# A change to a kernel

A Trainium2 kernel in Tile. Each change is traced through the code before it is run; then its result is given, and at the end why.

## The inputs

From the reference program:

~~~python
D_MODEL = 1024
BATCH = 1
SEQ = 2048
DEPTH = 2
N_A_LAYERS = DEPTH // 2
N_B_LAYERS = DEPTH - N_A_LAYERS
SSM_EXPAND = 2
D_INNER = SSM_EXPAND * D_MODEL
SSM_HEAD_DIM = 64
SSM_HEADS = D_INNER // SSM_HEAD_DIM
SSM_GROUPS = 4
SSM_STATE = 128
CONV_WIDTH = 4
CHUNK = 256
CONV_DIM = D_INNER + 2 * SSM_GROUPS * SSM_STATE
SSM_IN_DIM = D_INNER + CONV_DIM + SSM_HEADS
MLA_HEADS = 16
QK_NOPE = 64
QK_ROPE = 32
V_HEAD = 64
Q_LORA = 384
KV_LORA = 256
ROPE_BASE = 10000.0
Q_BLOCK = 128
MLA_IN_DIM = Q_LORA + MLA_HEADS * V_HEAD
EPS = 1e-6
kernel_name = "yoco_mamba2_mla_hybrid"
~~~

The reference program's inputs, by name, type and shape:

~~~text
x: float32 [1, 2048, 1024]
positions: int32 [1, 2048]
g_pre: float32 [2, 1024]
ssm_w_in: float32 [1, 1024, 5152]
ssm_conv_w: float32 [1, 4, 3072]
ssm_conv_b: float32 [1, 3072]
ssm_dt_bias: float32 [1, 32]
ssm_A_log: float32 [1, 32]
ssm_D: float32 [1, 32]
ssm_g_out: float32 [1, 2048]
ssm_w_out: float32 [1, 2048, 1024]
kv_g_in: float32 [1024]
kv_w_down: float32 [1024, 288]
kv_g_latent: float32 [256]
kv_w_up: float32 [256, 2048]
mla_w_in: float32 [1, 1024, 1408]
mla_g_q: float32 [1, 384]
mla_w_uq: float32 [1, 384, 1536]
mla_w_out: float32 [1, 1024, 1024]
g_final: float32 [1024]
~~~

## The kernel

This version passes the check below. Parts that the changes do not touch are left out, as marked.

~~~python
from contextlib import ExitStack, nullcontext
from itertools import zip_longest
import numpy as np
import concourse.bass as bass
import concourse.tile as tile
from concourse import mybir
from concourse._compat import with_exitstack
F32 = mybir.dt.float32
F32R = mybir.dt.float32r
BF16 = mybir.dt.bfloat16
F16 = mybir.dt.float16
I32 = mybir.dt.int32
AF = mybir.ActivationFunctionType
ALU = mybir.AluOpType
AX = mybir.AxisListType
PSUM = bass.MemoryType.PSUM
DRAM = bass.MemoryType.DRAM
P = 128
T = 2048
D = 1024
DI = 2048
G = 4
H = 32
NH = 16
EPS = 1e-6
TB = 512
NB = T // TB
KD = D // P
NEG = -1.0e30
WRAW = 5
WSP = 5
AHEAD = 10
UPS = (0, 1, 2, 3, 6, 4, 5)
SZ = 4
EV0 = ['big', 'Xp', 'big', 'Sp', 'wsp']
EV1 = ['big', 'yT', 'Xp', 'big', 'Sp']
HELD = 3
READY = 6
ROOM = 1600, 500, 250
TURN = 3
MSCALE = 64.0
LN16 = 2.772588722239781
MAGIC = 12582912.0
XSCALE = 1024.0
CSCALE = 2048.0
TINY = 2.0 ** -100
TWO_PI = 6.283185307179586
PI_LO = 3.1415925
INV = [
    1.0, 0.5623413324356079, 0.3162277638912201, 0.17782793939113617,
    0.10000000149011612, 0.05623413249850273, 0.03162277489900589, 0.017782794311642647,
    0.009999999776482582, 0.005623413249850273, 0.003162277629598975, 0.0017782794311642647,
    0.0010000000474974513, 0.000562341301701963, 0.0003162277571391314, 0.00017782794020604342,
]
PACKED = (("ident", P), ("triu", P), ("mask", P), ("g0", KD), ("go", 16), ("cw", 96), ("cb", 24),
          ("g1", KD), ("gk", KD), ("gkl", 2), ("gqs", 3), ("inv", 1),
          ("dtb", H), ("ea", H), ("Dsk", H))
PACK = sum(n for _, n in PACKED)
C1, C2, C3 = 6.28125, 1.93500518798828125e-3, 3.01991598196e-7
class Net:
    def __init__(self, tc, a):
        self.tc, self.nc, self.a = tc, tc.nc, a
        self.n = 0
        self.late = ["y", "Xd", "st0", "st1", "y", "Xd", "st2", "st3"]
    def name(self, s):
        self.n += 1
        return f"{s}_{self.n}"
    def t(self, pool, tag, shape, dt=F32, bufs=None):
        return pool.tile(shape, dt, name=self.name(tag), tag=tag, bufs=bufs)
    def mm3(self, out, l_hi, l_lo, r_hi, r_lo, start, stop):
        mm = self.nc.tensor.matmul
        mm(out, l_hi, r_hi, start=start, stop=False)
        mm(out, l_hi, r_lo, start=False, stop=False)
        mm(out, l_lo, r_hi, start=False, stop=stop)
    def sweep(self, nk, banks, weights, product, evacuate):
        ni, w = len(banks), {}
        order = [(k, i) for i in range(ni) for k in (0, 1)]
        order += [(k, i) for k in range(2, nk - 2) for i in range(ni)]
        order += [(k, i) for i in range(ni) for k in (nk - 2, nk - 1)]
        for n, (k, i) in enumerate(order):
            if k not in w:
                w[k] = weights(k)
# ... lines 83 to 87 left out
    def split(self, hi, lo, src, scale=None):
        nc = self.nc
        if scale is None:
            nc.scalar.activation(hi, src, AF.Copy)
            nc.vector.tensor_tensor(lo, src, hi.bitcast(F32), ALU.subtract)
        else:
            nc.scalar.activation(hi, src, AF.Copy, scale=scale)
            nc.vector.scalar_tensor_tensor(lo, src, scale, hi.bitcast(F32), ALU.mult, ALU.subtract)
    def pair16(self, hi, lo, src, scale=1.0):
        self.nc.scalar.activation(hi, src, AF.Copy, scale=scale)
        self.nc.vector.scalar_tensor_tensor(lo, src, scale, hi, ALU.mult, ALU.subtract)
    def kept(self, d, k, made, last):
        if k not in made:
            with self.tc.high_priority(AHEAD):
                c = min(2, last - k)
                u = self.t(self.wp, "wsp", [P, c, 2, d.shape[3]], F16, bufs=WSP)
                self.nc.sync.dma_start(u, d[k:k + c].rearrange("k p s c -> p k s c"))
            for j in range(c):
                made[k + j] = u[:, j, 0], u[:, j, 1]
        return made[k]
    def kept_late(self, d):
        with self.tc.high_priority(AHEAD):
            tag = self.late[0]
            self.late = self.late[1:] + self.late[:1]
            u = self.t(self.sp, tag, [P, 2, TB], F16, bufs=1 if tag[:2] == "st" else 2)
            self.nc.sync.dma_start(u, d)
        return u[:, 0], u[:, 1]
    def powers(self, ss, n, up, down):
        v = self.nc.vector
        ps = self.t(self.pp, "tr", [P, TB], bufs=4)
        self.nc.tensor.matmul(ps[:, :n], self.ones, ss, start=True, stop=True)
        x = self.t(self.sm, "pwx", [P, 4])[:, :n]
        v.tensor_scalar(x, ps[:, :n], 1e-30, None, ALU.max)
        e, f = (self.t(self.sm, f"pw{i}", [P, 4], I32)[:, :n] for i in range(2))
        v.tensor_scalar(e, x.bitcast(I32), 23, None, ALU.logical_shift_right)
# ... lines 123 to 128 left out
    def w_in(self, kind, g, k):
        w = self.a["ssm_w_in"][k * P:(k + 1) * P]
        if kind == 0:
            return w[:, DI + DI:DI + DI + 1024].rearrange("p (n q c) -> p n q c", n=2, q=G)[:, :, g, :]
        c0 = (2 - kind) * DI + g * 512
        return w[:, c0:c0 + 512]
    def scan(self, g, kinds, place, hold=False, early=0):
        nc = self.nc
        ss = self.t(self.sm, "ss", [P, 3, 4], bufs=2)
        todo = [(kind, i, 4 if kind == 0 else 2) for kind in kinds for i in range(2 if kind == 0 else 4)]
        def fetch(kind, i, per):
            x, n = place(kind), D // per
            for j in range(per):
                d = x[:, j * n:(j + 1) * n]
                nc.sync.dma_start(d.rearrange("p (n c) -> p n c", n=2) if kind == 0 else d,
                                  self.w_in(kind, g, per * i + j))
                if hold:
                    self.held[kind, g, per * i + j] = d
            return x
        ready = []
        for m, (kind, i, per) in enumerate(todo):
            while len(ready) < min(m + 1 + early, len(todo)):
                ready.append(fetch(*todo[len(ready)]))
            junk = self.t(self.sp, "yt", [P, D], BF16, bufs=2)
            nc.scalar.activation(junk, ready[m], AF.Square, accum_out=ss[:, kind, i:i + 1])
            if i == KD // per - 1:
                if kind == 0:
# ... lines 156 to 165 left out
    def settle(self):
        for d, u in self.owed:
            self.nc.sync.dma_start(d, u)
        self.owed = []
    def wpair(self, b, kind, g, k, w):
        if k in w:
            return w.pop(k)
        nc, n = self.nc, 256 if kind == 0 else 512
        with self.tc.high_priority(AHEAD):
            u = self.t(self.wp, "wsp", [P, 2, 2, n], F16, bufs=WSP)
            d = self.wi_d[kind][g, k // 2]
            if b == 0:
                raws = []
                for j in range(2):
                    raw = self.held.pop((kind, g, k + j), None)
                    if raw is None:
                        raw = self.t(self.wp, "wraw", [P, TB], bufs=WRAW)[:, :n]
                        nc.sync.dma_start(raw.rearrange("p (n c) -> p n c", n=2) if kind == 0 else raw,
                                          self.w_in(kind, g, k + j))
                    raws.append(raw)
                self.settle()
                for j, raw in enumerate(raws):
                    self.pair16(u[:, j, 0], u[:, j, 1], raw, self.up[:, g, kind:kind + 1])
                self.owed.append((d, u))
            else:
                self.settle()
# ... lines 192 to 194 left out
    def rsqrt(self, pool, ms, n):
# ... lines 196 to 202 left out
        for _ in range(3):
# ... lines 204 to 210 left out
        return y
    def rows_rms(self, tiles, junk, width):
        nc = self.nc
        ms = self.t(self.sm, "ms", [P, 4])
        for i, (x, j) in enumerate(zip(tiles, junk)):
            nc.scalar.activation(j, x, AF.Square, scale=float(width) ** -0.5,
                                 accum_out=ms[:, i:i + 1])
        return self.rsqrt(self.sm, ms[:, :len(tiles)], len(tiles))
    def transposed(self, tiles, k, tag="tr"):
        ps = self.t(self.pp, tag, [P, TB], bufs=4)
        for i, x in enumerate(tiles):
            self.nc.tensor.transpose(ps[:, i * P:(i + 1) * P], x[:, k * P:(k + 1) * P], self.ident)
        return ps
    def constants(self, cp):
        nc, a = self.nc, self.a
        self.pack = cp.tile([P, PACK], F32, name="pack")
        self.idb = cp.tile([P, P], BF16, name="idb")
        self.mk = cp.tile([P, P], BF16, name="mk")
        at = 0
        for name, n in PACKED:
            setattr(self, name, self.pack[:, at:at + n])
            at += n
    def layer_constants(self, cp):
# ... lines 234 to 238 left out
        self.ones_r = cp.tile([P, P], F32R, name="ones")
        self.ones = self.ones_r.bitcast(F32)
        nc.vector.memset(self.ones, 1.0)
        self.halo = cp.tile([P, 24, 3], F32, name="halo")
        nc.vector.memset(self.halo, 0.0)
        self.halfpi = cp.tile([P, 1], F32, name="halfpi")
        nc.vector.memset(self.halfpi, TWO_PI / 4)
        self.wdt = cp.tile([P, KD, 2, H], F16, name="wdt")
        self.up, self.down = (cp.tile([P, G, 3], F32, name=n) for n in ("up", "down"))
        self.half = cp.tile([P, G], F32, name="half")
        self.xdown = cp.tile([P, 1], F32, name="xdown")
        self.gou, self.wod = (cp.tile([P, n], F32, name=m) for m, n in (("gou", 16), ("wod", G)))
        self.ku = cp.tile([P, 1], F32, name="ku")
        self.gains = cp.tile([P, 2 * KD + 2 + 3 + 2], F32, name="gains")
        at = 0
# ... lines 254 to 256 left out
        self.mdown = cp.tile([P, 5], F32, name="mdown")
        self.kdown, self.qdown, self.ddown, self.gdown, self.ghalf = (self.mdown[:, i:i + 1] for i in range(5))
        self.dtdown = cp.tile([P, 1], F32, name="dtdown")
        ss = self.t(self.sm, "ss", [P, 3, 4], bufs=2)[:, 0, :2]
        junk = self.t(self.sp, "yt", [P, D], BF16, bufs=2)
# ... lines 262 to 275 left out
    def layers(self):
        with ExitStack() as ctx:
            tc = self.tc
            early = ExitStack()
            self.hh = early.enter_context(tc.tile_pool(name="hh", bufs=8, side="right"))
            self.wp = ctx.enter_context(tc.tile_pool(name="wp", bufs=4))
            self.sp = ctx.enter_context(tc.tile_pool(name="sp", bufs=2))
            cp = ctx.enter_context(tc.tile_pool(name="fc", bufs=1))
            self.fd = ctx.enter_context(tc.tile_pool(name="fd", bufs=2, space=DRAM))
            self.mamba(cp)
            self.mla(early)
# ... lines 287 to 289 left out
        self.xn, self.xT, self.dtv, self.conv, self.sz, self.yT, self.rr, self.hs = {}, {}, {}, {}, {}, {}, {}, {}
# ... lines 291 to 293 left out
        self.held, self.owed = {}, []
        first = [self.t(self.sp, "big", [P, D], bufs=2) for _ in range(2)]
        first += [self.t(self.hh, "hs", [P, D], bufs=4) for _ in range(4)]
        first += [self.t(self.sp, "yT", [P, D], bufs=4) for _ in range(4)]
        def later(kind):
            return self.t(self.hh, "hx", [P, D], bufs=4)
        def together(*parts):
            for group in zip_longest(*parts):
                yield
        def beneath(part, *others):
            for _ in part:
                for other in others:
                    next(other, None)
                yield
        def behind(part, n):
            for _ in range(n):
                yield
            yield from part
# ... lines 312 to 318 left out
        def thinned(part, n):
            for m, _ in enumerate(part):
                yield
                if m % n == n - 1:
                    yield
# ... lines 324 to 364 left out
    def second_weights(self):
# ... lines 366 to 368 left out
        def make(todo):
            raws = []
            for m, (src, gain, d) in enumerate(todo):
# ... lines 372 to 381 left out
                yield
        def rows(w, k, c0, n):
            return w[k * P:(k + 1) * P, c0:c0 + n]
        w_in = a["mla_w_in"]
# ... lines 386 to 435 left out
    def second_powers(self):
        nc, v, a = self.nc, self.nc.vector, self.a
        ss, first = self.t(self.sm, "hs", [P, 53], bufs=1), (0, 4, 13, 21, 45)
        def rows(w, k, c0, n):
            return w[k * P:(k + 1) * P, c0:c0 + n]
        pieces = [(rows(a["kv_w_up"], k, c * TB, TB), self.gkl[:, k:k + 1], ((0, 0, TB),))
# ... lines 442 to 448 left out
        at, raws = list(first), []
# ... lines 450 to 470 left out
        ps = self.t(self.pp, "tr", [P, TB], bufs=4)
# ... lines 472 to 482 left out
        for gain, made, i in ((self.gkl, self.gklu, 0), (self.gqs, self.gqu, 1), (self.gk, self.gku, 2),
                              (self.g1, self.g1u, 3)):
# ... lines 485 to 505 left out
    def prep(self, b, gain=None, tag="tr", each=4):
        xs = self.xn.pop(b)
        self.xT[b] = []
        for k in range(KD):
            ps = self.transposed(xs, k, tag)
            u = self.t(self.xq, "xT", [P, 2, TB], F16, bufs=8)
            self.pair16(u[:, 0, :], u[:, 1, :], ps, XSCALE if gain is None else gain[:, k:k + 1])
            self.xT[b].append(u)
            if k % each == each - 1:
                yield
    def xbc(self, b, g):
        nc, xT = self.nc, self.xT[b]
        outs = []
        for kind, chans, tag, bufs in ((0, [16 + g, 20 + g], "BC", 4), (1, [4 * g + j for j in range(4)], "xs", 8)):
            banks, made = [self.t(self.pp, "mm", [P, TB], bufs=4) for _ in chans], {}
            def weights(k):
                return self.wpair(b, kind, g, k, made)
            def product(bank, k, i, w, start, stop):
                s = slice(i * P, (i + 1) * P)
                self.mm3(bank, w[0][:, s], w[1][:, s], xT[k][:, 0, :], xT[k][:, 1, :], start, stop)
            def evacuate(bank, i):
                ch = chans[i]
                raw = self.t(self.sp, "craw", [P, TB + 3], bufs=3)
# ... lines 529 to 542 left out
    def zgate(self, b, g):
        nc, xT = self.nc, self.xT[b]
        banks, out, made = [self.t(self.pp, "mm", [P, TB], bufs=4) for _ in range(4)], [], {}
        def weights(k):
            return self.wpair(b, 2, g, k, made)
        def product(bank, k, i, w, start, stop):
            s = slice(i * P, (i + 1) * P)
            self.mm3(bank, xT[k][:, 0, s], xT[k][:, 1, s], *w, start, stop)
        def evacuate(bank, i):
            sz = self.t(self.sp, "sz", [P, TB], bufs=SZ)
            nc.scalar.activation(sz, bank, AF.Tanh, scale=self.half[:, g:g + 1])
            nc.vector.scalar_tensor_tensor(sz, sz, 1.0, bank, ALU.add, ALU.mult)
            out.append(sz)
        yield from self.sweep(KD, banks, weights, product, evacuate)
        self.sz[b, g] = out
    def rows_out(self, g, n, j):
        r0 = g * 512 + j * P
        return self.a["ssm_w_out"][r0:r0 + P, n * TB:(n + 1) * TB]
    def out_power(self, g):
# ... lines 562 to 576 left out
        yield
    def w_out(self, b, g, n, j, made):
        if j in made:
            return made.pop(j)
# ... lines 581 to 603 left out
    def outp(self, b, g):
# ... lines 605 to 610 left out
        for n in range(2):
            banks = [self.t(self.pp, "mm", [P, TB], bufs=4) for _ in range(4)]
            made = {}
            def weights(j):
                return self.w_out(b, g, n, j, made)
            def product(bank, j, i, w, start, stop):
                self.mm3(bank, yT[i][:, 0, j, :], yT[i][:, 1, j, :], *w, start, stop)
            def evacuate(bank, i):
                hv = hs[i][:, n * 512:(n + 1) * 512]
                nc.vector.scalar_tensor_tensor(hv, bank, rr[:, i:i + 1], hv, ALU.mult, ALU.add)
# ... lines 621 to 624 left out
    def steps(self, b):
        nc, v, xT = self.nc, self.nc.vector, self.xT[b]
        ps = self.t(self.pp, "tr", [P, TB], bufs=4)
# ... lines 628 to 634 left out
        ps = self.t(self.pp, "tr", [P, TB], bufs=4)
# ... lines 636 to 640 left out
        def tmp(tag):
            return self.t(self.sp, tag, [P, P])
        def b4(x):
            return x.unsqueeze(1).to_broadcast([P, 4, H])
        def v4(x):
            return x.rearrange("p (c h) -> p c h", c=4)
# ... lines 647 to 649 left out
        nc.scalar.activation(e, e, AF.Exp, scale=-1.0)
# ... lines 651 to 662 left out
        ps = self.t(self.pp, "tr", [P, TB], bufs=4)
# ... lines 664 to 668 left out
        nc.scalar.activation(ecum, cum, AF.Exp, scale=-1.0)
        nc.scalar.activation(dec, ps[:, P:2 * P], AF.Exp, scale=-1.0)
        v.tensor_tensor(wend, ps[:, P:2 * P], cum, ALU.subtract)
        nc.scalar.activation(wend, wend, AF.Exp, scale=-1.0)
        v.tensor_tensor(wend, wend, dt, ALU.mult)
        v.tensor_copy(cT, ps[:, 2 * P:3 * P])
        d = self.fd.tile([P, P], F32, name=self.name("cumT"), tag="cumT")
# ... lines 676 to 678 left out
    def ssd(self, b, g):
# ... lines 680 to 685 left out
        def v8(x):
            return x.rearrange("p (h d) -> p h d", h=8)
        def pair(tag, n, bufs):
            return self.t(self.sp, tag, [P, 2, n], F32R, bufs=bufs)
        def halves(u, x):
            act(u[:, 0], x, AF.Copy)
            nc.gpsimd.tensor_tensor(u[:, 1], x, u[:, 0].bitcast(F32), ALU.subtract)
            return u
        def turn(y):
            ps = self.t(self.pp, "tr", [P, TB], bufs=4)
            for j in range(4):
                nc.tensor.transpose(ps[:, j * P:(j + 1) * P], y[:, j * P:(j + 1) * P], self.ident)
            u = self.t(self.sp, "yT", [P, 2, 4, P], F16 if b else F32R, bufs=4)
            (self.pair16 if b else self.split)(u[:, 0], u[:, 1], ps.rearrange("p (j t) -> p j t", j=4))
            self.yT[b, g].append(u)
# ... lines 701 to 703 left out
        for c in range(4):
            s = slice(c * P, (c + 1) * P)
            h0 = c * H + g * 8
            def heads(x):
                return x[:, h0:h0 + 8].unsqueeze(2).to_broadcast([P, 8, 64])
            first = b == 0 and c == 0
            last = b == NB - 1 and c == 3
            def between():
                pi = self.t(self.pp, "tr", [P, TB], bufs=4)
                self.mm3(pi, Ct[:, 0], Ct[:, 1], old[:, 0], old[:, 1], True, True)
                t = self.t(self.sp, "yt", [P, TB], bufs=2)
                v.tensor_tensor(v8(t), v8(pi), heads(ecum), ALU.mult)
                return t
            E = self.t(self.sp, "big", [P, D], bufs=2).rearrange("p (h t) -> p h t", h=8)
# ... lines 718 to 726 left out
            CB = self.t(self.sp, "CB", [P, P], bufs=2)
# ... lines 728 to 802 left out
    def ev(self, dt=F32R):
        self.evs = self.evs[1:] + self.evs[:1]
        tag = self.evs[0]
        if tag == "wsp":
            return self.t(self.wp, tag, [P, 2, TB], dt, bufs=WSP)
        bufs = {"big": 2, "yT": 4}.get(tag, 1)
        return self.t(self.sp, tag, [P, 2, TB], dt, bufs=bufs)
    def mla(self, early):
        def go(part, n=99):
            for _ in range(n):
                if next(part, self) is self:
                    break
        for b in range(NB):
# ... lines 816 to 847 left out
            go(after)
            self.xT.pop(NB + b)
            if b == NB - 2:
                early.close()
                self.open_heads()
    def rope_tables(self, b):
# ... lines 854 to 862 left out
        for c in (C1, C2, C3):
            v.scalar_tensor_tensor(ang, k, -c, ang, ALU.mult, ALU.add)
        v.tensor_scalar(ang, ang, PI_LO, -PI_LO, ALU.min, ALU.max)
        cos = self.t(self.sp, "sz", [P, TB], bufs=4)
        v.scalar_tensor_tensor(cos, ang, -1.0, ang, ALU.mult, ALU.max)
        nc.scalar.activation(cos, cos, AF.Sin, scale=-1.0, bias=self.halfpi)
        nc.scalar.activation(ang, ang, AF.Sin)
        return cos, ang
    def rope(self, p1, p2, cos, sin, d1, d2, n, t0, scale=1.0):
        nc, v = self.nc, self.nc.vector
        for pa, fa, pb, fb, op, d in ((p1, cos, p2, sin, ALU.subtract, d1), (p1, sin, p2, cos, ALU.add, d2)):
            x = self.t(self.sp, "cacc", [P, TB], bufs=2)
            y = self.t(self.sp, "craw", [P, TB], bufs=3)
            v.tensor_tensor(x[:n], pa[:n], fa[:n], ALU.mult)
            v.tensor_tensor(y[:n], pb[:n], fb[:n], ALU.mult)
            v.tensor_tensor(x[:n], x[:n], y[:n], op)
            u = self.ev(F16)
            self.pair16(u[:n, 0, :], u[:n, 1, :], x[:n], scale)
            nc.gpsimd.dma_start(d[:, :, t0:t0 + TB], u[:n])
    def token_gemm(self, xT, w, width, tag):
        banks = [self.t(self.pp, tag, [P, TB], bufs=4) for _ in range(4)]
        for k in range(KD):
            u = w(k)
            for i in range(4):
                s = slice(i * P, (i + 1) * P)
                self.mm3(banks[i][:, :width], xT[k][:, 0, s], xT[k][:, 1, s],
                         u[0][:, :width], u[1][:, :width], k == 0, k == KD - 1)
        return banks
    def latent(self, banks, width, total, down):
        nc = self.nc
        raw = [self.t(self.sp, "xs", [P, TB], bufs=8) for _ in range(4)]
        for i in range(4):
            nc.scalar.activation(raw[i][:, :total], banks[i][:, :total], AF.Copy, scale=down)
        nrm = [x[:, :width] for x in raw]
        r = self.rows_rms(nrm, [self.t(self.sp, "yt", [P, D], BF16, bufs=2)[:, :width] for _ in raw], width)
        for i in range(4):
            nc.vector.tensor_scalar(nrm[i], nrm[i], r[:, i:i + 1], None, ALU.mult)
        return nrm, raw
    def turned(self, nrm, scale, tag):
        out = []
        for k in range(nrm[0].shape[1] // P):
            ps = self.transposed(nrm, k)
            u = self.t(self.sp, tag, [P, 2, TB], F16, bufs=4)
            self.pair16(u[:, 0], u[:, 1], ps, scale)
            out.append((u[:, 0], u[:, 1]))
        return out
    def mla_kv_down(self, b, tables):
        nc, made = self.nc, {}
        banks = self.token_gemm(self.xT[NB + b], lambda k: self.kept(self.wd_d, k, made, KD), 288, "mm")
        nrm, raw = self.latent(banks, 256, 288, self.ddown)
        yield
        self.cT = self.turned(nrm, CSCALE, "BC")
        pk = []
        for j in range(2):
            ps = self.t(self.pp, "tr", [P, TB], bufs=4)
            for i in range(4):
                nc.tensor.transpose(ps[0:16, i * P:(i + 1) * P], raw[i][:, 256 + 16 * j:272 + 16 * j], self.ident)
            pk.append(ps)
        self.rope(pk[0], pk[1], *tables, self.kr_d[0:16], self.kr_d[16:32], 16, b * TB, self.ku[:16])
    def mla_cq(self, b):
        made = {}
        banks = self.token_gemm(self.xT[NB + b], lambda k: self.kept(self.wq_d, k, made, KD), 384, "tr")
        nrm, _ = self.latent(banks, 384, 384, self.gdown)
        yield
        self.qT += self.turned(nrm, XSCALE, "yT")
    def mla_gate(self, b, n):
        nc, v, xT, t0, made = self.nc, self.nc.vector, self.xT[NB + b], b * TB, {}
        banks = [self.t(self.pp, "mm" if n == 0 else "tr", [P, TB], bufs=4) for _ in range(4)]
        def weights(k):
            return self.kept_late(self.wg_d[n][k]) if b + n else self.kept(self.wg_d[n], k, made, KD)
        def product(bank, k, i, w, start, stop):
            s = slice(i * P, (i + 1) * P)
            self.mm3(bank, w[0][:, s], w[1][:, s], xT[k][:, 0, :], xT[k][:, 1, :], start, stop)
        def evacuate(bank, i):
            sz = self.t(self.sp, "xs", [P, TB], bufs=8)
            nc.scalar.activation(sz, bank, AF.Tanh, scale=self.ghalf)
            v.scalar_tensor_tensor(sz, sz, 1.0, bank, ALU.add, ALU.mult)
            r0 = n * 512 + i * P
            (nc.sync if b == NB - 1 else nc.gpsimd).dma_start(self.gate_d[r0:r0 + P, t0:t0 + TB], sz)
        yield from self.sweep(KD, banks, weights, product, evacuate)
    def mla_up(self, b, tables):
        nc, cT, t0 = self.nc, self.cT, b * TB
        def bank(tag):
            return self.t(self.pp, tag, [P, TB], bufs=4)
        def chan(xT, u, i, tag):
            ps, s = bank(tag), slice(i * P, (i + 1) * P)
            for k, x in enumerate(xT):
                self.mm3(ps, u[k][0][:, s], u[k][1][:, s], x[0], x[1], k == 0, k == len(xT) - 1)
            return ps
        def out(ps, d, scale):
            u = self.ev(F16)
            self.pair16(u[:, 0, :], u[:, 1, :], ps, scale)
            nc.gpsimd.dma_start(d[:, :, t0:t0 + TB], u)
        def groups():
            for n in UPS:
                made, nk = {}, 2 if n < 4 else 3
                yield n, [self.kept(self.wu_d[n], k, made, nk) for k in range(nk)]
        todo = groups()
        ahead = next(todo)
        while ahead:
            (n, w), ahead = ahead, next(todo, None)
            qT = self.qT
            for i in range(2 if n == 6 else 4):
# ... lines 966 to 968 left out
                elif n < 4:
                    ps, s = bank("tr"), slice(i * P, (i + 1) * P)
                    for k in range(2):
                        self.mm3(ps, cT[k][0][:, s], cT[k][1][:, s], *w[k], k == 0, k == 1)
                    u = self.ev(F16).rearrange("p a b -> p (a b)")
                    uv = u.rearrange("p (h s d) -> p h s d", h=8, s=2)
                    self.pair16(uv[:, :, 1, :], uv[:, :, 0, :], ps.rearrange("p (h d) -> p h d", h=8), 2.0 ** -15)
                    c0 = (n - 2) * 1024
                    nc.gpsimd.dma_start(self.v_d[t0 + i * P:t0 + (i + 1) * P, c0:c0 + 1024], u)
                elif n < 6:
                    out(chan(qT, w, i, "mm"), self.qn_d[r0:r0 + P], self.qdown)
                else:
                    self.rope(chan(qT, w, i, "mm"), chan(qT, w, i + 2, "mm"), *tables, self.q1_d[i * P:(i + 1) * P],
                              self.q2_d[i * P:(i + 1) * P], P, t0, self.qdown)
                yield
    def open_heads(self):
        nc = self.nc
        self.tail = ExitStack()
        self.hp = self.tail.enter_context(
            self.tc.tile_pool(name="hp", bufs=2, side="right", reuse_waits="tile"))
        kv = [self.t(self.hp, f"K{i}", [P, 4 * T], F16, bufs=1) for i in range(2)]
        self.keys = [u[0:98, 0:2 * T].rearrange("p (s t) -> p s t", s=2) for u in kv]
        self.vals = [u[:, 2 * T:2 * T + T // P * 130].rearrange("p (k d) -> p k d", d=130) for u in kv]
        self.quer = {}
        for i in range(2):
            nc.gpsimd.memset(self.keys[i][96:98, 0, :], MSCALE)
            nc.gpsimd.memset(self.vals[i][:, :, 128:130], 2.0 ** -14)
        self.load_k(0, 0, NB - 1)
    def load_vq(self):
        self.load_k(0, NB - 1, NB)
        self.load_q(0, 0)
        self.load_v(0)
        self.load_q(0, 1)
    def load_k(self, h, lo, hi):
        nc, ts, K = self.nc, slice(lo * TB, hi * TB), self.keys[h % 2]
        nc.sync.dma_start(K[0:64, :, ts], self.kn_d[h * 64:(h + 1) * 64, :, ts])
        nc.sync.dma_start(K[64:96, :, ts], self.kr_d[:, :, ts])
    def load_v(self, h):
        V = self.vals[h % 2]
        self.nc.sync.dma_start(V[:, :, 0:128], self.v_d[:, h * P:(h + 1) * P].rearrange("(k p) d -> p k d", p=P))
    def load_q(self, h, n):
        nc, ts = self.nc, slice(n * TB, (n + 1) * TB)
        Q = self.quer[h, n] = self.t(self.xq, "xT", [98, 2, TB], F16, bufs=8)
        nc.sync.dma_start(Q[0:64], self.qn_d[h * 64:(h + 1) * 64, :, ts])
        nc.sync.dma_start(Q[64:80], self.q1_d[h * 16:(h + 1) * 16, :, ts])
        nc.sync.dma_start(Q[80:96], self.q2_d[h * 16:(h + 1) * 16, :, ts])
    def load_wo(self, k):
        raw = self.t(self.wo, "wr", [P, 2, TB], bufs=4)
        self.nc.sync.dma_start(raw.rearrange("p n c -> p (n c)"), self.a["mla_w_out"][k * P:(k + 1) * P, :])
        self.wraw.append(raw)
    def attention(self):
        with ExitStack() as ctx:
            self.wo = self.tail.enter_context(self.tc.tile_pool(name="wo", bufs=1, side="right", reuse_waits="tile"))
            self.wraw = []
            sp = ctx.enter_context(self.tc.tile_pool(name="asp", bufs=2, reuse_waits="tile"))
            self.ap = ctx.enter_context(self.tc.tile_pool(name="ap", bufs=2, space=PSUM, reuse_waits="tile"))
            with self.tc.manual_schedule(engines={mybir.EngineType.PE}):
                self.heads(sp)
    def heads(self, sp):
        nc, v, act, mm = self.nc, self.nc.vector, self.nc.scalar.activation, self.nc.tensor.matmul
        keys, vals, quer = self.keys, self.vals, self.quer
        turned = [self.t(sp, f"nm{i}", [P, 32], F16, bufs=1) for i in range(3)]
        ln16 = self.t(sp, "ln16", [P, 1], bufs=1)
        nc.gpsimd.memset(ln16, LN16)
        for u in turned:
            nc.gpsimd.memset(u, 0.0)
        fence = self.t(sp, "fence", [P, 2 * TB + P], BF16, bufs=1)
        nc.gpsimd.memset(fence[:, :2 * TB], 0.0)
        nc.gpsimd.tensor_copy(fence[:, 2 * TB:], self.mk)
        def cuts(kv):
            first = kv if kv <= 2 * TB else TB if kv <= 3 * TB else 2 * TB
            return [(0, first)] + ([(first, kv - first)] if kv > first else [])
        jobs = [(h, qb) for h in range(NH) for qb in range(NB)]
        chunks, ends, cols = [], [], [0]
        for n, (h, qb) in enumerate(jobs):
            for j in range(4):
                parts = cuts(qb * TB + (j + 1) * P)
                for i, (c0, w) in enumerate(parts):
                    chunks.append((n, j, i, c0, w, i == len(parts) - 1))
                    cols.append(cols[-1] + w + P)
            ends.append(len(chunks))
        duos = [(n, kb) for n, (h, qb) in enumerate(jobs) for kb in range(0, 4 * qb + 4, 2)]
        due = [cols[ends[duos[min(i + (READY if i > 8 else 3), len(duos) - 1)][0]]] for i in range(len(duos))]
        for i in range(len(duos) - 2, -1, -1):
            n, kb = duos[i + 1]
            left = kb - 4 * jobs[n][1]
            due[i] = max(due[i], due[i + 1] - (ROOM[0] if left < 0 else ROOM[1 + left // 2]))
        peak, outs, pairs = {}, {}, {}
        def bank():
            return self.t(self.ap, "s", [P, 2, TB], bufs=3)
        def maxima(n, j, i, c0, w, last):
            h, qb = jobs[n]
            if (j, i) == (0, 0):
                peak[n] = self.t(sp, "mx", [P, 2, 4], bufs=4)
                if n + 2 < len(jobs):
                    self.load_q(*jobs[n + 2])
            Q, K, qs = quer[h, qb], keys[h % 2], slice(j * P, (j + 1) * P)
            s = bank().rearrange("p a b -> p (a b)")
            for at in range(0, w, TB):
                c = min(TB, w - at)
                mm(s[:, at:at + c], Q[0:96, 0, qs], K[0:96, 0, c0 + at:c0 + at + c], start=True, stop=True)
            at = 2 * TB + P - w if last else 0
            junk = self.t(sp, "junk", [P, 2 * TB], BF16, bufs=1)
            v.tensor_tensor_reduce(junk[:, :w], s[:, :w], fence[:, at:at + w], -1.0 / MSCALE,
                                   peak[n][:, i - 1, j:j + 1] if i else 3.0e38, ALU.add, ALU.min,
                                   accum_out=peak[n][:, i, j:j + 1])
            if last and j == 3:
                e = peak.pop(n)[:, i]
                u = turned[n % 3]
                act(u[:, 0:4], e, AF.Copy)
                nc.gpsimd.tensor_tensor(u[:, 4:8], e, u[:, 0:4], ALU.subtract)
                r = self.t(sp, "rT", [P, 32], F16, bufs=2)
                v.transpose(r, u)
                nc.sync.dma_start(self.m_d[n], r)
                rows = self.m_d[n].rearrange("(g r) q -> r g q", r=32)
                for k in range(2):
                    nc.sync.dma_start(quer[h, qb][96 + k:97 + k, 0, :].rearrange("p (j g q) -> p j g q", j=4, q=32),
                                      rows[4 * k:4 * k + 4].unsqueeze(0))
        def scores(n, kb):
            h, qb = jobs[n]
            Q, K, s = quer[h, qb], keys[h % 2], bank()
            ja, jb = max(kb - 4 * qb, 0), max(kb + 1 - 4 * qb, 0)
            at, end = ja * P, 2 * TB - jb * P
            for b, j in enumerate((ja, jb)):
                ks, c = slice((kb + b) * P, (kb + b + 1) * P), slice(j * P, TB)
                o = s[:, 1, 0:TB - j * P] if b else s[:, 0, c]
                mm(o, K[0:98, 0, ks], Q[0:98, 0, c], start=True, stop=False)
                mm(o, K[0:96, 0, ks], Q[0:96, 1, c], start=False, stop=False)
                mm(o, K[0:96, 1, ks], Q[0:96, 0, c], start=False, stop=kb < 4 * qb)
                if kb >= 4 * qb:
                    mm(o[:, 0:P], self.mk, self.idb, start=False, stop=True)
            s = s.rearrange("p a b -> p (a b)")[:, at:end]
            x = self.t(sp, "x", [P, 2 * TB], bufs=3)
            act(x[:, at:end], s, AF.Exp, bias=ln16)
            u = self.t(sp, "PTs", [P, 2, 2 * TB], F16, bufs=HELD + 2)
            act(u[:, 0, at:end], x[:, at:end], AF.Copy)
            if kb < 4 * qb:
                lows(u, x, at, end, nc.gpsimd)
            else:
                fresh.append((u, x, at, end, v))
            return u
        def lows(u, x, at, end, engine):
            cut = [at, TB, end] if engine is nc.gpsimd else [at, end]
            for a, b in zip(cut, cut[1:]):
                engine.tensor_tensor(u[:, 1, a:b], x[:, a:b], u[:, 0, a:b], ALU.subtract)
        def values(n, kb, u):
            h, qb = jobs[n]
            V = vals[h % 2]
            if kb == 0:
                outs[n] = self.t(self.ap, "o", [P, 4, P], bufs=2)
            for b in range(2):
                k = kb + b
                jj = max(k - 4 * qb, 0)
                for j in range(jj, 4):
                    o = outs[n][:, j]
                    at = TB + (j - jj) * P if b else j * P
                    hi, lo = u[:, 0, at:at + P], u[:, 1, at:at + P]
                    mm(o[:, 0:64], hi, V[:, k, 0:64], start=k == 0 and j == 0, stop=False, skip_group_check=True)
                    mm(o[:, 0:65], hi, V[:, k, 64:129], start=False, stop=False, skip_group_check=True)
                    mm(o[:, 0:65], lo, V[:, k, 64:129], start=False, stop=k == 4 * qb + j, skip_group_check=True)
            if kb == 4 * qb + 2:
                finish(n)
            if kb == 4 * NB - 2 and h + 2 < NH:
                self.load_k(h + 2, 0, NB)
                self.load_v(h + 2)
        def finish(n):
            h, qb = jobs[n]
            O = outs.pop(n)
            ri = self.t(sp, "ri", [P, 4], bufs=2)
            v.reciprocal(ri, O[:, :, 64])
            if (h // 2, qb) not in pairs:
                pairs[h // 2, qb] = self.t(sp, "Op", [P, 4, 2, 64], bufs=6)
            v.tensor_tensor(pairs[h // 2, qb][:, :, h % 2, :], O[:, :, 0:64],
                            ri.unsqueeze(2).to_broadcast([P, 4, 64]), ALU.mult)
            if h % 2:
                later.append((step[0] + TURN, lambda: store(h, qb)))
        def store(h, qb):
            op = pairs.pop((h // 2, qb))
            ps = bank()[:, 0]
            for j in range(4):
                nc.tensor.transpose(ps[:, j * P:(j + 1) * P], op[:, j].rearrange("p h d -> p (h d)"), self.ident)
            o = self.t(sp, "Os", [P, TB], bufs=2)
            act(o, ps, AF.Copy)
            r0 = (h // 2) * P
            done = nc.sync.dma_start(self.o_d[r0:r0 + P, qb * TB:(qb + 1) * TB], o)
            if h == NH - 3:
                with self.tc.issue_after(done.ins):
                    self.load_wo(qb)
        step, later, held, fresh, made = [0], [], [], [], 0
        self.load_k(1, 0, NB)
        self.load_v(1)
        def waiting():
            for at, f in list(later):
                if at <= step[0]:
                    later.remove((at, f))
                    f()
        for i, (n, kb) in enumerate(duos):
            step[0] = i
            while cols[made] < due[i]:
                maxima(*chunks[made])
                made += 1
            waiting()
            if fresh:
                lows(*fresh.pop())
            held.append((n, kb, scores(n, kb)))
            if len(held) > HELD:
                values(*held.pop(0))
        lows(*fresh.pop())
        while held:
            step[0] += 1
            values(*held.pop(0))
            waiting()
        while later:
            step[0] += 1
            waiting()
    def back(self):
        nc, a, v, hp = self.nc, self.a, self.nc.vector, self.hp
        with ExitStack() as ctx:
            sp = ctx.enter_context(self.tc.tile_pool(name="bsp", bufs=2, reuse_waits="tile"))
            self.sp = sp
            us = self.t(self.sm, "us", [P, KD])
            nc.sync.dma_start(us, self.us_d.rearrange("(k p) -> p k", p=P))
            W = []
            def weights(k):
                if 2 <= k < 6:
                    W.append(self.t(self.wo, "W", [P, 2, 2, TB], F32R, bufs=4))
                elif k % 2 == 0:
                    pair = self.t(hp, f"K{k // 6}", [P, 2, 2, 2, TB], F32R, bufs=1)
                    W.extend((pair[:, 0], pair[:, 1]))
                hi, lo = W[k][:, :, 0], W[k][:, :, 1]
                nc.scalar.activation(hi, self.wraw[k], AF.Copy)
                nc.gpsimd.tensor_tensor(lo, self.wraw[k], hi.bitcast(F32), ALU.subtract)
                if k + 4 < KD:
                    self.load_wo(k + 4)
            def gated(b, k):
                early = b == 0 and k < 2
                ts, rows = slice(b * TB, (b + 1) * TB), slice(k * P, (k + 1) * P)
                if early:
                    s = self.t(self.xq, "xT", [P, 2, TB], bufs=8)
                else:
                    s = self.t(sp, "os", [P, 2, TB], bufs=3)
                o, gt = s[:, 0], s[:, 1]
                nc.sync.dma_start(o, self.o_d[rows, ts])
                nc.sync.dma_start(gt, self.gate_d[rows, ts])
# ... lines 1213 to 1216 left out
                return u
            def bank(n):
                return self.t(self.pp, ("mm", "tr")[n], [P, TB], bufs=4)
            def products(ps, u, k, i, n):
                s = slice(i * P, (i + 1) * P)
                self.mm3(ps, u[:, 0, s], u[:, 1, s], W[k][:, n, 0], W[k][:, n, 1], k == 0, k == KD - 1)
            def residual(h, ps, n):
                hv = h[:, n * 512:(n + 1) * 512]
                v.tensor_tensor(hv, hv, ps, ALU.add)
            def final(b, tiles, at):
                r = self.rows_rms(tiles, [self.t(sp, "junk", [P, D], BF16, bufs=2) for _ in tiles], D)
                for i, h in enumerate(tiles):
                    r0 = b * TB + (at + i) * P
                    v.scalar_tensor_tensor(h, h, r[:, i:i + 1], gf, ALU.mult, ALU.mult)
                    nc.sync.dma_start(a["out"][r0:r0 + P, :], h)
            def rows(b):
                hs = [self.t(sp, "h", [P, D], bufs=5) for _ in range(4)]
                for i in range(4):
                    r0 = b * TB + i * P
                    nc.sync.dma_start(hs[i], self.h_d[r0:r0 + P, :])
                return hs
            banks = {(n, i): bank(n) for n in range(2) for i in range(4)}
            for k in range(KD):
                weights(k)
# ... lines 1241 to 1244 left out
                if k == 2:
                    gf = sp.tile([P, D], F32, name="gf")
                    nc.sync.dma_start(gf, a["g_final"].partition_broadcast(P))
            hs = rows(0)
            for b in range(1, NB):
# ... lines 1250 to 1259 left out
                if b < NB - 1:
                    for n in range(2):
                        for i in range(4):
                            banks[n, i] = bank(n)
                        for k in range(KD):
                            for i in range(4):
                                products(banks[n, i], oT[k], k, i, n)
            for i, h in enumerate(hs):
                ms = self.t(sp, "ms", [P, 2], bufs=2)
                for n in range(2):
                    ps, hv = bank(n), h[:, n * 512:(n + 1) * 512]
                    for k in range(KD):
                        products(ps, oT[k], k, i, n)
                    residual(h, ps, n)
                    nc.scalar.activation(self.t(sp, "junk", [P, D], BF16, bufs=2)[:, :512], hv, AF.Square,
                                         scale=float(D) ** -0.5, accum_out=ms[:, n:n + 1])
                    if n == 0:
# ... lines 1277 to 1284 left out
    def run(self):
        tc = self.tc
        with ExitStack() as whole:
            cp = whole.enter_context(tc.tile_pool(name="const", bufs=1))
            dp = whole.enter_context(tc.tile_pool(name="dram", bufs=1, space=DRAM))
            banks = ExitStack()
            self.pp = banks.enter_context(tc.tile_pool(name="pp", bufs=4, space=PSUM, reuse_waits="tile"))
            self.sm = whole.enter_context(tc.tile_pool(name="sm", bufs=4))
            self.constants(cp)
            self.h_d = dp.tile([T, D], F32, name="h_d")
            self.gate_d = dp.tile([D, T], F32, name="gate_d")
            self.o_d = dp.tile([D, T], F32, name="o_d")
            self.m_d = dp.tile([NH * NB, P, 32], F16, name="m_d")
            self.qn_d = dp.tile([1024, 2, T], F16, name="qn_d")
            self.q1_d = dp.tile([256, 2, T], F16, name="q1_d")
            self.q2_d = dp.tile([256, 2, T], F16, name="q2_d")
            self.kn_d = dp.tile([1024, 2, T], F16, name="kn_d")
            self.kr_d = dp.tile([32, 2, T], F16, name="kr_d")
            self.v_d = dp.tile([T, 2048], F16, name="v_d")
            self.wd_d = dp.tile([KD, P, 2, 288], F16, name="wd_d")
            self.wq_d = dp.tile([KD, P, 2, 384], F16, name="wq_d")
            self.wg_d = [dp.tile([KD, P, 2, TB], F16, name=f"wg{n}_d") for n in range(2)]
            self.wu_d = [dp.tile([2 if n < 4 else 3, P, 2, TB], F16, name=f"wu{n}_d") for n in range(7)]
            self.us_d = dp.tile([1024], F32, name="us_d")
            self.wi_d = [dp.tile([G, KD // 2, P, 2, 2, n], F16, name=f"wi{i}_d") for i, n in enumerate((256, 512, 512))]
            self.wo_d = dp.tile([G, 2, 2, P, 2, 2, TB], F16, name="wo_d")
            self.xq = whole.enter_context(tc.tile_pool(name="xq", bufs=8, side="right"))
# ... lines 1312 to 1314 left out
            self.pp = banks.enter_context(tc.tile_pool(name="pe", bufs=4, space=PSUM, reuse_waits="tile"))
# ... lines 1316 to 1318 left out
def layout(x, positions, g_pre, ssm_w_in, ssm_conv_w, ssm_conv_b, ssm_dt_bias, ssm_A_log, ssm_D,
           ssm_g_out, ssm_w_out, kv_g_in, kv_w_down, kv_g_latent, kv_w_up, mla_w_in, mla_g_q,
           mla_w_uq, mla_w_out, g_final):
    def cols(v):
        return np.asarray(v).reshape(-1, P).T
    i = np.arange(P)
    up = np.asarray(kv_w_up).reshape(256, NH, 2, 64)
    uq = np.asarray(mla_w_uq)[0].reshape(384, NH, 96)
    pack = {
# ... lines 1328 to 1330 left out
        "inv": np.tile(np.array(INV, np.float32), P // 16)[:, None],
        "g0": cols(g_pre[0]), "g1": cols(g_pre[1]), "go": cols(ssm_g_out[0]),
        "cw": np.asarray(ssm_conv_w)[0].reshape(4, 24, P).transpose(2, 1, 0).reshape(P, 96),
        "cb": cols(ssm_conv_b[0]), "gk": cols(kv_g_in), "gkl": cols(kv_g_latent), "gqs": cols(mla_g_q[0]),
        "dtb": np.tile(np.asarray(ssm_dt_bias), (P, 1)), "ea": np.tile(np.asarray(ssm_A_log), (P, 1)),
        "Dsk": np.tile(np.asarray(ssm_D), (P, 1)),
# ... lines 1337 to 1349 left out
def kernel(**inputs):
    import concourse.bacc as bacc
    from concourse.bass_utils import run_bass_kernel_spmd
    arrays = layout(**inputs)
    nc = bacc.Bacc("TRN2", target_bir_lowering=False, num_devices=1)
    aps = {}
    for k, v in arrays.items():
        aps[k] = nc.dram_tensor(f"in_{k}_dram", v.shape, mybir.dt.from_np(v.dtype), kind="ExternalInput").ap()
    aps["out"] = nc.dram_tensor("out_0_dram", (T, D), F32, kind="ExternalOutput").ap()
# ... lines 1359 to 1363 left out
~~~

## The check

Each version is built for the chip and then run in the instruction-level simulator with its race detector on. The run must end, and the outputs must be finite and agree with the reference within bounds. A version can fail by a data race, a semaphore race, a deadlock, NaN or inf, wrong values, a read of memory that it has not written, or a refusal by the build. The simulator fills memory that was never written with NaN and refuses most reads of bytes that still belong to an earlier tile. Tile gives a tile its slot at its first write; tiles of one tag take their slots in the order in which the code first writes them, while other ready work may be reordered; a deadlock over slots is found when the kernel is built.

## Change 1, to the kernel above

~~~diff
--- before.py
+++ after.py
@@ -35,8 +35,8 @@
 EV0 = ['big', 'Xp', 'big', 'Sp', 'wsp']
 EV1 = ['big', 'yT', 'Xp', 'big', 'Sp']
 HELD = 3
-READY = 6
-ROOM = 1600, 500, 250
+READY = 8
+ROOM = 1700, 1300, 900
 TURN = 3
 MSCALE = 64.0
 LN16 = 2.772588722239781
@@ -1032,12 +1032,11 @@
         nc.gpsimd.memset(ln16, LN16)
         for u in turned:
             nc.gpsimd.memset(u, 0.0)
-        fence = self.t(sp, "fence", [P, 2 * TB + P], BF16, bufs=1)
-        nc.gpsimd.memset(fence[:, :2 * TB], 0.0)
-        nc.gpsimd.tensor_copy(fence[:, 2 * TB:], self.mk)
+        fence = self.t(sp, "fence", [P, TB + P], BF16, bufs=1)
+        nc.gpsimd.memset(fence[:, :TB], 0.0)
+        nc.gpsimd.tensor_copy(fence[:, TB:], self.mk)
         def cuts(kv):
-            first = kv if kv <= 2 * TB else TB if kv <= 3 * TB else 2 * TB
-            return [(0, first)] + ([(first, kv - first)] if kv > first else [])
+            return [(at, min(TB, kv - at)) for at in range(0, kv, TB)]
         jobs = [(h, qb) for h in range(NH) for qb in range(NB)]
         chunks, ends, cols = [], [], [0]
         for n, (h, qb) in enumerate(jobs):
@@ -1045,7 +1044,7 @@
                 parts = cuts(qb * TB + (j + 1) * P)
                 for i, (c0, w) in enumerate(parts):
                     chunks.append((n, j, i, c0, w, i == len(parts) - 1))
-                    cols.append(cols[-1] + w + P)
+                    cols.append(cols[-1] + w + 2 * P)
             ends.append(len(chunks))
         duos = [(n, kb) for n, (h, qb) in enumerate(jobs) for kb in range(0, 4 * qb + 4, 2)]
         due = [cols[ends[duos[min(i + (READY if i > 8 else 3), len(duos) - 1)][0]]] for i in range(len(duos))]
@@ -1055,20 +1054,18 @@
             due[i] = max(due[i], due[i + 1] - (ROOM[0] if left < 0 else ROOM[1 + left // 2]))
         peak, outs, pairs = {}, {}, {}
         def bank():
-            return self.t(self.ap, "s", [P, 2, TB], bufs=3)
+            return self.t(self.ap, "s", [P, TB], bufs=6)
         def maxima(n, j, i, c0, w, last):
             h, qb = jobs[n]
             if (j, i) == (0, 0):
-                peak[n] = self.t(sp, "mx", [P, 2, 4], bufs=4)
+                peak[n] = self.t(sp, "mx", [P, 4, 4], bufs=4)
                 if n + 2 < len(jobs):
                     self.load_q(*jobs[n + 2])
             Q, K, qs = quer[h, qb], keys[h % 2], slice(j * P, (j + 1) * P)
-            s = bank().rearrange("p a b -> p (a b)")
-            for at in range(0, w, TB):
-                c = min(TB, w - at)
-                mm(s[:, at:at + c], Q[0:96, 0, qs], K[0:96, 0, c0 + at:c0 + at + c], start=True, stop=True)
-            at = 2 * TB + P - w if last else 0
-            junk = self.t(sp, "junk", [P, 2 * TB], BF16, bufs=1)
+            s = bank()
+            mm(s[:, :w], Q[0:96, 0, qs], K[0:96, 0, c0:c0 + w], start=True, stop=True)
+            at = TB + P - w if last else 0
+            junk = self.t(sp, "junk", [P, TB], BF16, bufs=1)
             v.tensor_tensor_reduce(junk[:, :w], s[:, :w], fence[:, at:at + w], -1.0 / MSCALE,
                                    peak[n][:, i - 1, j:j + 1] if i else 3.0e38, ALU.add, ALU.min,
                                    accum_out=peak[n][:, i, j:j + 1])
@@ -1086,27 +1083,31 @@
                                       rows[4 * k:4 * k + 4].unsqueeze(0))
         def scores(n, kb):
             h, qb = jobs[n]
-            Q, K, s = quer[h, qb], keys[h % 2], bank()
-            ja, jb = max(kb - 4 * qb, 0), max(kb + 1 - 4 * qb, 0)
-            at, end = ja * P, 2 * TB - jb * P
-            for b, j in enumerate((ja, jb)):
+            Q, K = quer[h, qb], keys[h % 2]
+            x = self.t(sp, "x", [P, 2 * TB], bufs=4)
+            u = self.t(sp, "PTs", [P, 2, 2 * TB], F16, bufs=HELD + 2)
+            held.append((n, kb, u))
+            ends = []
+            for b in range(2):
+                j = max(kb + b - 4 * qb, 0)
                 ks, c = slice((kb + b) * P, (kb + b + 1) * P), slice(j * P, TB)
-                o = s[:, 1, 0:TB - j * P] if b else s[:, 0, c]
-                mm(o, K[0:98, 0, ks], Q[0:98, 0, c], start=True, stop=False)
-                mm(o, K[0:96, 0, ks], Q[0:96, 1, c], start=False, stop=False)
-                mm(o, K[0:96, 1, ks], Q[0:96, 0, c], start=False, stop=kb < 4 * qb)
+                s = bank()[:, c]
+                mm(s, K[0:98, 0, ks], Q[0:98, 0, c], start=True, stop=False)
+                mm(s, K[0:96, 0, ks], Q[0:96, 1, c], start=False, stop=False)
+                mm(s, K[0:96, 1, ks], Q[0:96, 0, c], start=False, stop=kb < 4 * qb)
                 if kb >= 4 * qb:
-                    mm(o[:, 0:P], self.mk, self.idb, start=False, stop=True)
-            s = s.rearrange("p a b -> p (a b)")[:, at:end]
-            x = self.t(sp, "x", [P, 2 * TB], bufs=3)
-            act(x[:, at:end], s, AF.Exp, bias=ln16)
-            u = self.t(sp, "PTs", [P, 2, 2 * TB], F16, bufs=HELD + 2)
+                    mm(s[:, 0:P], self.mk, self.idb, start=False, stop=True)
+                o = x[:, TB:2 * TB - j * P] if b else x[:, c]
+                act(o, s, AF.Exp, bias=ln16)
+                ends.append(j * P)
+                if b == 0:
+                    yield
+            at, end = ends[0], 2 * TB - ends[1]
             act(u[:, 0, at:end], x[:, at:end], AF.Copy)
             if kb < 4 * qb:
                 lows(u, x, at, end, nc.gpsimd)
             else:
                 fresh.append((u, x, at, end, v))
-            return u
         def lows(u, x, at, end, engine):
             cut = [at, TB, end] if engine is nc.gpsimd else [at, end]
             for a, b in zip(cut, cut[1:]):
@@ -1126,6 +1127,8 @@
                     mm(o[:, 0:64], hi, V[:, k, 0:64], start=k == 0 and j == 0, stop=False, skip_group_check=True)
                     mm(o[:, 0:65], hi, V[:, k, 64:129], start=False, stop=False, skip_group_check=True)
                     mm(o[:, 0:65], lo, V[:, k, 64:129], start=False, stop=k == 4 * qb + j, skip_group_check=True)
+                if b == 0:
+                    yield
             if kb == 4 * qb + 2:
                 finish(n)
             if kb == 4 * NB - 2 and h + 2 < NH:
@@ -1144,7 +1147,7 @@
                 later.append((step[0] + TURN, lambda: store(h, qb)))
         def store(h, qb):
             op = pairs.pop((h // 2, qb))
-            ps = bank()[:, 0]
+            ps = bank()
             for j in range(4):
                 nc.tensor.transpose(ps[:, j * P:(j + 1) * P], op[:, j].rearrange("p h d -> p (h d)"), self.ident)
             o = self.t(sp, "Os", [P, TB], bufs=2)
@@ -1162,21 +1165,35 @@
                 if at <= step[0]:
                     later.remove((at, f))
                     f()
+        def some(due):
+            nonlocal made
+            while cols[made] < due:
+                maxima(*chunks[made])
+                made += 1
+        some(due[0])
         for i, (n, kb) in enumerate(duos):
             step[0] = i
-            while cols[made] < due[i]:
-                maxima(*chunks[made])
-                made += 1
+            old, base = fresh[:], cols[made]
+            fresh.clear()
+            first = scores(n, kb)
+            second = values(*held.pop(0)) if len(held) > HELD - 1 and i >= HELD else iter(())
+            next(first, None)
+            some(base + (due[i] - base) // 4)
+            next(second, None)
+            some(base + (due[i] - base) // 2)
+            next(first, None)
+            some(base + (due[i] - base) * 3 // 4)
+            while old:
+                lows(*old.pop(0))
+            next(second, None)
             waiting()
-            if fresh:
-                lows(*fresh.pop())
-            held.append((n, kb, scores(n, kb)))
-            if len(held) > HELD:
-                values(*held.pop(0))
-        lows(*fresh.pop())
+            some(due[i])
+        while fresh:
+            lows(*fresh.pop(0))
         while held:
             step[0] += 1
-            values(*held.pop(0))
+            for _ in values(*held.pop(0)):
+                pass
             waiting()
         while later:
             step[0] += 1
~~~

### Trace

1. Hunks in order.
 - READY becomes 8 and ROOM becomes (1700, 1300, 900). These are only list arithmetic for `due`.
 - `fence` shrinks to [P, 640] BF16, and `cuts` now gives 512-column pieces. The charge per chunk is w + 2P.
 - PSUM tag "s" goes from [P,2,TB] x3 to [P,TB] x6. `mx` is [P,4,4] and `junk` is [P,TB]. `maxima` issues one matmul.
 - `scores` becomes a generator: tag "x" gets 4 slots, there are two Exp calls, and `held.append` sits inside.
 - `values` becomes a generator with one yield. `store` takes a whole "s" tile.
 - The main loop interleaves two generators with `some(...)`, and `waiting()` moves.

2. PSUM space. One [P,512] fp32 tile is 2048 bytes, one bank. Six "s" plus two "o" make 8 banks, as 3x2+2 did. Each matmul writes at most 512 columns inside one bank. The halves of a duo now occupy separate tiles, and their start flags clear only their own bank. Space closes.

3. SBUF. "x" adds 4096 bytes, `fence` saves 1024, `junk` saves 1024, and `mx` adds 32 bytes in each of 4 slots. Net growth is about 2.1 KiB. The attention-time pools, roughly: asp 54 KiB, hp 32, wo up to 48, xq up to 32, constants a few. This is near 172 KiB against about 208 usable, so it closes.

4. `cuts` and `mx`. For qb, kv = 512qb + 128(j+1), so `range(0, kv, TB)` yields qb+1 parts for every j. At qb=3, i reaches 3, inside the 4 rows. `peak.pop(n)[:, i]` reads row qb, whose four columns were each written at their last part. `peak[n][:, i - 1, j:j + 1]` was written by the preceding chunk. It is a same-engine scalar, which the Trainium skill (VectorE: DVE Perf Modes) says needs a semaphore; Tile's dependency tracking emits it. Closes.

5. `fence` indices. For last, at = 640 - w. With w=128, at=512 gives the mask only; with w=512, at=128 gives 384 zeros and the mask. Not last means w=512 and at=0, all zeros. All columns are written by the memset and the copy. Closes.

6. `scores` layout. On a full duo, b=0 writes x[0:512] and b=1 writes x[512:1024]. For kb=4qb: x[0:512] and x[512:896], with at=0 and end=896. For kb=4qb+2: x[256:512] and x[512:640], with at=256 and end=640. The Copy and `lows` read exactly those ranges. `values` reads b=1 at TB+(j-jj)P, ending at 896 and 640. No unwritten byte is read. The local `ends` shadows the outer list only inside `scores`, and the outer one is used only for `due`, computed earlier.

7. Generator progress. `first` is called twice: to the yield after b=0, then to its end. `second` likewise, so `finish` and the next head's loads do run. At i=3 `held` has three entries and the pop gives duo 0, before `next(first)` appends duo 3. That is the same lag of three as before. At i=0..2 `second` is empty. The tail runs each generator with a for loop. Closes.

8. `lows` timing. Could `values` read low halves before they are written? A diagonal duo i puts an entry in `fresh`; iteration i+1 copies it to `old` and runs it. `values(i)` starts at i+3. The last duo's entry is drained before the tail. `fresh.clear()` follows the slice copy, so nothing is lost.

9. Slots of "x" and "PTs". x_i needs one of four slots, and the last reader of x_{i-4}, `lows`, is traced by i-3. PTs_i takes the slot of u_{i-5}, whose values ended at i-2. No slot waits on later code. "o" is opened at kb=0 and closed by `finish(n)` before the next job's values begin.

10. Does `scores(i)` precede its maxima in the fixed PE order? Now scores run before `some(due[i])`. For i=0, `some(due[0])` goes first. For i>0, `due[i-1]` covers the job of duo i+2 or i+7. Thus job(i) is complete, and its rows 96:98 are written by code already traced. The negative differences in `base + ...` merely make `some` idle.

11. Could maxima run so far ahead that they read keys not loaded yet? Column totals per job are 3072qb + 2304: 2304, 5376, 8448, 11520, together 27648. A head has 20 duos, and ROOM allows 12x1700+4x1300+4x900 = 29200, so there is no backward drift. Relative to the start of head h+1, the backward recursion gives V(24)=27648, V(20)=22048, V(18)=19848, V(14)=13448, V(12)=10048, V(11)=8348, V(7)=2748, V(6)=1048, V(5)=-652, V(4)=0. Head h+1 maxima therefore begin at offset 6 of head h. `load_k(h+1)` is traced when the last values of head h-1 end, at offset 2. It comes first. For head 1, the load is before the loop.

12. The start. The i<=8 branch of `due` uses 3, but the recursion gives due[4]=26096, due[3]=24796, due[1]=21396, due[0]=20496. That is inside job 3 (16128 to 27648), head 0 keys only. No head 1 key is read before its load.

13. Query slots, tag "xT", 8. `maxima(n)` loads Q(n+2). Job (h+1,3) starts at offset 16 (V=16848 > 16128), with scores at (h,3): live are (h,3), (h+1,0..3), (h+2,0..1), seven. Job (h+1,2) starts at offset 11 with scores at (h,2): (h,2), (h,3), four of h+1, one of h+2, seven. At the start six are live. Never above 8, so the PE order does not wait on itself. A chunk's overshoot at offset 15 stays below 16128 because a new job needs due above it.

14. `store` and pairs. "Op" has 6 slots: four during an even head, and the pending qb3 plus the next head's qb0 at the seam. `waiting()` later in an iteration delays the release by less than one step. The bank is read by ACT only, after its transposes. Closes.

15. Bank conflicts and accumulation. Matmuls interleaved between the halves of `values` go to "s" banks, never to "o". The only start flag in "o" is at k==0, j==0, as required for four groups sharing a zero region by the Trainium skill (PSUM, Partial Sum Buffer). Each "s" bank has one reading engine, and reuse waits for it. GpSimd touches only tiles in SBUF.

16. The omitted parts (back, run and others) are not edited; nothing is inferred from them. The riskiest access is the early maxima reading keys of head h+1 and its Q slot. It is closed by the offset 6 against 2 count and by seven live tiles of eight. No fault was found, so the forecast is a pass.

Verdict before the run: it passes the check (chance of passing: 88 in 100).

### Result

The version passed the check.

## Why change 1 passed

A near version deadlocked:

~~~text
DeadlockException: Deadlock detected!
Tile xT_4131_21958 (needed by I-21959, InstDMACopy from kernel.py::1012) is waiting for a slot of tag 'xT' of pool 'xq' (bufs=8); all of that tag's slots are held by xT_3978_21454, xT_3979_21459, xT_4009_21678, xT_4020_21706, xT_4039_21750, xT_4066_21810, xT_4101_21886, xT_4112_21914.
If the tiles on a line above must be live at the same time, raise bufs= for their tag or give some of them another tag.
  line 1375, in kernel: with tile.TileContext(nc) as tc:
~~~

From that version to this one:

~~~diff
--- before.py
+++ after.py
@@ -36,6 +36,6 @@
 EV1 = ['big', 'yT', 'Xp', 'big', 'Sp']
 HELD = 3
-READY = 6
-ROOM = 1300, 1100, 700
+READY = 8
+ROOM = 1700, 1300, 900
 TURN = 3
 MSCALE = 64.0
@@ -1179,12 +1179,13 @@
             second = values(*held.pop(0)) if len(held) > HELD - 1 and i >= HELD else iter(())
             next(first, None)
-            some(base + (due[i] - base) // 3)
+            some(base + (due[i] - base) // 4)
+            next(second, None)
+            some(base + (due[i] - base) // 2)
             next(first, None)
+            some(base + (due[i] - base) * 3 // 4)
             while old:
                 lows(*old.pop(0))
             next(second, None)
-            some(base + (due[i] - base) * 2 // 3)
             waiting()
-            next(second, None)
             some(due[i])
         while fresh:
~~~

The easiest break is the query slots. `maxima` calls `self.load_q(*jobs[n + 2])`, and a Q tile is freed only after the scores of its job, on a PE stream kept in code order. How far maxima run ahead is set by `due`, through `ROOM`.

One head costs 27648 columns (2304 + 5376 + 8448 + 11520). `ROOM = 1700, 1300, 900` lets a head absorb 12x1700 + 4x1300 + 4x900 = 29200, so the backward recursion does not accumulate. `due[0]` is 20496, inside job 3, and the later peak is seven live query tiles of eight.

The near version's `ROOM = 1300, 1100, 700` absorbs only 22800 a head, 4848 too little. Over 16 heads the total is 442368 columns, and the recursion can give back at most 363700 before duo 0, so `due[0]` is at least 78668. Job 6 begins at 35328. `some(due[0])` therefore reaches the maxima of job 6, which load Q of job 8, a ninth `xT` tile, before any scores have freed job 0. The message shows this: `xT_4131_21958` waits while eight tiles, likely jobs 0 to 7, hold every slot.

The deciding rule comes from the code's arithmetic and the message's slot count.

On a chip. No chip run of this version is shown, and a pass in the simulator leaves that open.

The trace in hindsight. The forecast was right. Steps 11 to 13 decided it: 29200 against 27648, `due[0]` = 20496, seven live query tiles; all recount correctly. One value in step 11 is false: "V(5)=-652". `due[i] = max(due[i], ...)` keeps the base of offset 5, whose duo plus 8 lies in job 3 of the same head, so V(5) is 0 in every head but the first. In head 0 the base uses 3 instead of 8, so there -652 holds (due[5] = 26996) and V(4)=0 does not, as the due[4]=26096 of step 12 shows. The start at offset 6 stands. The pass settles for the build and simulator the space estimate of step 3 and the slot counts of steps 9, 13 and 14.

To carry over. When a change retunes a look-ahead schedule whose deadlines are propagated backward, compare the work per period with the allowance per period. Then count the live tiles of each tag loaded ahead, at the start and at the seam between heads.
